# A change to a kernel

A Trainium2 kernel in Tile for eight cores. Each change is traced through the code before it is run; then its result is given, and at the end why.

## The inputs

From the reference program:

~~~python
D_MODEL = 1024
BATCH = 1
SEQ = 512
DEPTH = 2
CHUNK = 64
Q_BLOCK = 128
HEAD_DIM = 64
D_MIX = D_MODEL
A_HEADS = 6
A_LEFT_CHUNKS = 8
A_REL_MAX = 128
A_NUM_REL = CHUNK + A_REL_MAX
B_HEADS = 5
IDX_HEADS = 8
IDX_DIM = 32
TOPK_MAX = 256
C_HEADS = 5
C_Q_RANK = 384
C_KV_RANK = 256
C_NOPE = 64
C_ROPE = 32
C_V = 64
D_FF = 2816
ROPE_THETA = 10000.0
EPS = 1e-6
NEG = -1e30
A_W = A_HEADS * HEAD_DIM
B_W = B_HEADS * HEAD_DIM
C_W = C_HEADS * C_V
IN_SIZES = (A_W, A_W, A_W, B_W, B_W, B_W, IDX_HEADS * IDX_DIM, IDX_DIM, IDX_HEADS,
            C_Q_RANK, C_KV_RANK, C_ROPE)
D_IN = 3 * A_W + 3 * B_W + IDX_HEADS * IDX_DIM + IDX_DIM + IDX_HEADS + C_Q_RANK + C_KV_RANK + C_ROPE
kernel_name = "hybrid_streaming_chunkattn_dsa_mla_macaron"
_drawn_inputs = setup_float32
def setup_float32(seed: int = 0) -> dict:
    key = jax.random.key(0)
    ks = jax.random.split(key, 20)
    f32 = jnp.float32
    def nrm(k, shape, scale):
        return jax.random.normal(k, shape, f32) * scale
    def gain(k, n):
        return 1.0 + 0.02 * jax.random.normal(k, (DEPTH, n), f32)
    return {
        "x": jax.random.normal(ks[0], (BATCH, SEQ, D_MODEL), f32),
        "ffn1_norm": gain(ks[1], D_MODEL),
        "ffn1_w_gate": nrm(ks[2], (DEPTH, D_MODEL, D_FF), D_MODEL ** -0.5),
        "ffn1_w_up": nrm(ks[3], (DEPTH, D_MODEL, D_FF), D_MODEL ** -0.5),
        "ffn1_w_down": nrm(ks[4], (DEPTH, D_FF, D_MODEL), D_FF ** -0.5),
        "mix_norm": gain(ks[5], D_MODEL),
        "w_in": nrm(ks[6], (DEPTH, D_MODEL, D_IN), D_MODEL ** -0.5),
        "a_rel_bias": nrm(ks[7], (DEPTH, A_HEADS, A_NUM_REL), 0.1),
        "c_q_norm": gain(ks[8], C_Q_RANK),
        "c_kv_norm": gain(ks[9], C_KV_RANK),
        "c_w_uq": nrm(ks[10], (DEPTH, C_Q_RANK, C_HEADS * (C_NOPE + C_ROPE)), C_Q_RANK ** -0.5),
        "c_w_ukv": nrm(ks[11], (DEPTH, C_KV_RANK, C_HEADS * (C_NOPE + C_V)), C_KV_RANK ** -0.5),
        "w_out": nrm(ks[12], (DEPTH, D_MIX, D_MODEL), D_MIX ** -0.5),
        "ffn2_norm": gain(ks[13], D_MODEL),
        "ffn2_w_gate": nrm(ks[14], (DEPTH, D_MODEL, D_FF), D_MODEL ** -0.5),
        "ffn2_w_up": nrm(ks[15], (DEPTH, D_MODEL, D_FF), D_MODEL ** -0.5),
        "ffn2_w_down": nrm(ks[16], (DEPTH, D_FF, D_MODEL), D_FF ** -0.5),
        "final_norm": 1.0 + 0.02 * jax.random.normal(ks[17], (D_MODEL,), f32),
    }
def setup_float32(seed=0):
    import zlib
    import numpy as np
    out = dict(_drawn_inputs(seed))
    spreads = {}
    factors = {'ffn1_norm': 3.369,
     'mix_norm': 3.299,
     'a_rel_bias': 5.274,
     'c_q_norm': 8.0,
     'c_kv_norm': 8.0,
     'ffn2_norm': 4.291,
     'final_norm': 2.871}
    for name, (base, spread) in spreads.items():
        noise = np.random.default_rng([zlib.crc32(name.encode()), seed]).standard_normal(out[name].shape)
        drawn = base * np.exp(spread * noise) if base else spread * noise
        out[name] = __import__('jax').numpy.asarray(drawn.astype(out[name].dtype))
    for name, factor in factors.items():
        out[name] = (out[name] * factor).astype(out[name].dtype)
    return out
def setup_inputs():
    return {k: jnp.asarray(v).astype(jnp.bfloat16) for k, v in setup_float32(0).items()}
~~~

## The kernel

This version passes the check below. Parts that the changes do not touch are left out, as marked.

~~~python
import numpy as np
import ml_dtypes
import concourse.bass as bass
from concourse import mybir
F16 = mybir.dt.float16
F32 = mybir.dt.float32
BF = mybir.dt.bfloat16
ACT = mybir.ActivationFunctionType
ALU = mybir.AluOpType
AX = mybir.AxisListType
PSUM = bass.MemoryType.PSUM
G8 = [list(range(8))]
ALL = ("core_a", "core_b", "hbm")
EPS = 1e-6
NSTEP = 19
def input_shard_spec():
    return {
        "ffn1_w_gate": (None, None, ALL),
        "ffn1_w_up": (None, None, ALL),
        "ffn1_w_down": (None, ALL, None),
        "ffn2_w_gate": (None, None, ALL),
        "ffn2_w_up": (None, None, ALL),
        "ffn2_w_down": (None, ALL, None),
    }
# ... lines 25 to 28 left out
    def rope_tab(d):
        inv = np.float32(10000.0) ** (-np.arange(0, d, 2, dtype=np.float32) / np.float32(d))
        ang = (pos[:, None] * inv[None, :]).astype(np.float32)
        rows = np.arange(128) % d % (d // 2)
        return np.cos(ang)[:, rows].T, np.sin(ang)[:, rows].T
# ... lines 34 to 37 left out
    def rperm(d):
        m = np.zeros((128, 128), np.float32)
        h = d // 2
        for o in range(128):
            i = o % d
            if i < h:
                m[o + h, o] = -1.0
            else:
                m[o - h, o] = 1.0
        return m
# ... lines 48 to 71 left out
def kernel(tc, ins, outs):
    nc = tc.nc
    V, S, P, GP = nc.vector, nc.scalar, nc.tensor, nc.gpsimd
    tabs = {k: nc.inline_tensor(v, name="tab_" + k) for k, v in _tables().items()}
    from contextlib import ExitStack
    with ExitStack() as es:
        cpool = es.enter_context(tc.tile_pool(name="const", bufs=1))
        wpool = es.enter_context(tc.tile_pool(name="ffw", bufs=2))
        apool = es.enter_context(tc.tile_pool(name="atw", bufs=1))
        spool = es.enter_context(tc.tile_pool(name="sb", bufs=1))
        tpool = es.enter_context(tc.tile_pool(name="tmp", bufs=1))
        t2pool = es.enter_context(tc.tile_pool(name="tmp2", bufs=2))
        t3pool = es.enter_context(tc.tile_pool(name="tmp3", bufs=3))
        fpool = es.enter_context(tc.tile_pool(name="tmpf", bufs=5))
        ps = es.enter_context(tc.tile_pool(name="ps", bufs=6, space=PSUM))
        pm = es.enter_context(tc.tile_pool(name="pm", bufs=2, space=PSUM))
        def acc():
            return ps.tile([128, 512], F32, name="acc")
        def sm():
            return pm.tile([128, 512], F32, name="sm")
        es.enter_context(tc.manual_schedule(engines={mybir.EngineType.PE, mybir.EngineType.Activation, mybir.EngineType.DVE}))
        cb = cpool.tile([128, 768], BF, name="cb")
        S.dma_start(out=cb[:], in_=tabs["cb"][:, :])
        idb, jjb, twob, oneb = (cb[:, i * 128:(i + 1) * 128] for i in range(4))
        msel = cb[:, 512:768]
        X4 = spool.tile([128, 4, 1024], BF, name="b2")
# ... lines 98 to 100 left out
        gst = cpool.tile([66, 128], BF, name="gst")
# ... lines 102 to 113 left out
        cf = cpool.tile([128, 448], F32, name="cf")
        GP.dma_start(out=cf[:], in_=tabs["cf"][:, :])
        r64, r32, ii2, onef = cf[:, 0:128], cf[:, 128:256], cf[:, 256:320], cf[:, 320:448]
        idh = cpool.tile([128, 128], F16, name="idh")
        ffw, attw = {}, {}
        pend = []
        issued = []
        DEP = mybir.DependencyInfo(mybir.DependencyClass.Sync, mybir.DependencyReason.DATA)
        OUTST = 3
        def later(out, in_):
            pend.append((out, in_))
        def pump(n, after=None):
            for i in range(min(n, len(pend))):
                out, in_ = pend.pop(0)
                d = nc.sync.dma_start(out=out, in_=in_)
                if after is not None:
                    tc.add_manual_dep(d.ins, after.ins.name, DEP, reason="prefetch window")
                if len(issued) >= OUTST:
                    tc.add_manual_dep(d.ins, issued[-OUTST].ins.name, DEP, reason="few prefetches in flight")
                issued.append(d)
        def plan_ffn(l, which):
            g = wpool.tile([128, 8, 352], BF, name="wg")
            u = wpool.tile([128, 8, 352], BF, name="wu")
            d = wpool.tile([128, 3, 1024], BF, name="wd")
            wg_, wu_ = ins[which + "_w_gate"], ins[which + "_w_up"]
            for a, b_ in ((0, 4), (4, 8)):
                for t, w_ in ((g, wg_), (u, wu_)):
                    later(t[:, a:b_, :], w_[l, a * 128:b_ * 128].rearrange("(k p) f -> p k f", p=128))
            wdn = ins[which + "_w_down"][l]
            later(d[:, 0:2, :], wdn[0:256, :].rearrange("(k p) f -> p k f", p=128))
            later(d[0:96, 2, :], wdn[256:352, :])
            ffw[l, which] = (g, u, d)
        def plan_att(l):
            wt = apool.tile([128, 8, 3080], BF, name="win")
            for c0, c1 in ((1152, 3080), (0, 1152)):
                for k in range(8):
                    later(wt[:, k, c0:c1], ins["w_in"][l, k * 128:(k + 1) * 128, c0:c1])
            w = [wt[:, k, :] for k in range(8)]
            uq = apool.tile([128, 3, 480], BF, name="uq")
            ukv = apool.tile([128, 2, 640], BF, name="ukv")
            later(uq[:], ins["c_w_uq"][l].rearrange("(k p) f -> p k f", p=128))
            later(ukv[:], ins["c_w_ukv"][l].rearrange("(k p) f -> p k f", p=128))
            attw[l] = [w, wt, uq, ukv]
        def plan_wo(l):
            wo = apool.tile([128, 8, 1024], BF, name="wo")
            for t in range(0, 8, 2):
                later(wo[:, t:t + 2, :], ins["w_out"][l, t * 128:(t + 2) * 128].rearrange("(k p) f -> p k f", p=128))
            attw[l].append(wo)
        def repl_att(l):
            w, wt, uq, ukv = attw[l]
            wrep = apool.tile([128, 8, 2, 4, 32], BF, name="wrep")
            uqn = apool.tile([128, 3, 5, 64], BF, name="uqn")
            ukn = apool.tile([128, 2, 5, 64], BF, name="ukn")
            uqr = apool.tile([128, 3, 5, 4, 32], BF, name="uqr")
            for i, c in ((0, 2368), (1, 3048)):
                GP.tensor_copy(wrep[:, :, i, :, :], wt[:, :, c:c + 32].unsqueeze(2).to_broadcast([128, 8, 4, 32]))
            GP.tensor_copy(ukn[:], ukv[:].rearrange("p k (h c) -> p k h c", c=128)[:, :, :, 0:64])
            uqv = uq[:].rearrange("p k (h c) -> p k h c", c=96)
            GP.tensor_copy(uqn[:], uqv[:, :, :, 0:64])
            for k in range(3):
                GP.tensor_copy(uqr[:, k], uqv[:, k, :, 64:96].unsqueeze(2).to_broadcast([128, 5, 4, 32]))
            attw[l] = [w, wrep, uqn, uqr, ukn, ukv]
        plan_ffn(0, "ffn1")
        pump(2)
        xtok = spool.tile([64, 1024], BF, name="tok")
        nc.sync.dma_start(out=xtok[:], in_=ins["x"][0, bass.ds(pid * 64, 64), :])
        pump(4)
        nc.sync.dma_start(out=idh[:], in_=tabs["ch"][:, :])
        ropet = cpool.tile([128, 4, 64], F32, name="ropet")
        nc.sync.dma_start(out=ropet[:], in_=tabs["rope"][bass.ds(pid, 1)].rearrange("o p a b -> (o p) a b"))
        maskt = cpool.tile([128, 512], BF, name="maskt")
        nc.sync.dma_start(out=maskt[:], in_=tabs["mask"][bass.ds(pid, 1)].rearrange("o p a -> (o p) a"))
        toep = cpool.tile([96, 2, 576], BF, name="toep")
        nc.sync.dma_start(out=toep[:], in_=tabs["toep"][bass.ds(pid, 1)].rearrange("o p a b -> (o p) a b"))
        brow = cpool.tile([12, 192], BF, name="brow")
        nc.sync.dma_start(out=brow[:], in_=ins["a_rel_bias"][:, :, :].rearrange("l h r -> (l h) r"))
        p2 = cpool.tile([64, NSTEP + 1], F32, name="p2")
        nc.sync.dma_start(out=p2[:], in_=tabs["p2"][:, :])
        hot = cpool.tile([128, 1], F32, name="hot")
        V.memset(hot[:], 0.0)
        S.activation(hot[:], hot[:], ACT.Exp)
        gps = pm.tile([128, 66], BF, name="sm")
        P.transpose(gps[:], gst[:], idb[0:66, 0:66])
        gains = cpool.tile([128, 66], F32, name="gains")
        V.tensor_copy(gains[:], gps[:])
        def gain(nm, l):
            r0, n = goff[nm]
            return gains[:, r0 + l * n: r0 + (l + 1) * n]
        HI0 = spool.tile([128, 8, 512], BF, name="b0")
        LO0 = spool.tile([128, 8, 512], BF, name="b1")
        g0 = gain("ffn1_norm", 0)
        for k in range(8):
            tp = ps.tile([128, 512], BF, name="acc")
# ... lines 207 to 210 left out
        xT = spool.tile([128, 8, 64], F32, name="xT")
        def load_residual():
            xps = pm.tile([128, 8, 64], BF, name="sm")
            for k in range(8):
                P.transpose(xps[:, k, :], xtok[:, k * 128:(k + 1) * 128], idb[0:64, 0:64])
            V.tensor_copy(xT[:], xps[:])
            S.activation(sq[:], xT[:], ACT.Square)
        mhalf = cpool.tile([64, 2], F32, name="mhalf")
        GP.memset(mhalf[:], -0.5)
        mone = cpool.tile([128, 1], F32, name="mone")
        GP.memset(mone[:], -1.0)
        rv = cpool.tile([64, 1], F32, name="rv")
        GP.memset(rv[:], 1.0)
        GR = cpool.tile([128, 8, 64], F32, name="GR")
        sq = cpool.tile([128, 8, 64], F32, name="sq")
        QD = cpool.tile([128, 2, 8, 128], F16, name="QD")
        GP.memset(QD[:], 0.0)
        QI = cpool.tile([128, 2, 8, 64], F16, name="QI")
        GP.memset(QI[:], 0.0)
        XB = cpool.tile([128, 6, 64], F32, name="XB")
        GP.memset(XB[:], 0.0)
        bT = cpool.tile([96, 2, 12], BF, name="bT")
        edr = nc.dram_tensor("edr", [12, 576], BF)
        biases = {}
        def build_bias():
            bps = pm.tile([96, 2, 12], BF, name="sm")
            for i in range(2):
                P.transpose(bps[:, i, :], brow[:, i * 96:(i + 1) * 96], idb[0:12, 0:12])
            V.tensor_copy(bT[:], bps[:])
            ev = fpool.tile([12, 576], BF, name="f2k")
            for c0, c1 in ((0, 288), (288, 576)):
                p_ = sm()
                for i in range(2):
                    P.matmul(p_[0:12, 0:288], lhsT=bT[:, i, :], rhs=toep[:, i, c0:c1], start=(i == 0), stop=(i == 1))
                V.tensor_copy(ev[:, c0:c1], p_[0:12, 0:288])
            GP.dma_start(out=edr[:, :], in_=ev[:])
        def load_bias(l):
            bt = cpool.tile([128, 3, 512], BF, name="bias")
            base = edr[:, :]
            for t in range(3):
                for g in range(2):
                    hrow = l * 6 + 2 * t + g
                    src = bass.AP(base.tensor, hrow * 576, [[1, 64], [1, 512]])
                    S.dma_start(out=bt[g * 64:(g + 1) * 64, t, :], in_=src)
            GP.tensor_tensor(bt[:], bt[:], maskt[:].unsqueeze(1).to_broadcast([128, 3, 512]), op=ALU.add)
            biases[l] = bt
        PC = ((0, 5), (5, 8))
        def piece(flat, pc):
            a, b_ = pc
            return flat[:, a * 512:b_ * 512].rearrange("p (r k t) -> p r k t", r=8, t=64)
        def flat3(v4):
            return v4.rearrange("p r k t -> p r (k t)")
        def exchange(*jobs):
            with tc.collective(replica_groups=G8, shared_outs=[j[0] for j in jobs], sems=len(jobs)) as cc:
                for (o, i, kw), sem in zip(jobs, cc.sems):
                    inc = cc.remote_dma_broadcast_einops(o, i, remote_sem=sem, **kw)
                    cc.wait_inc(sem, inc, acquire=[o])
        def warm(n, after=None):
            p_ = sm()
            if after is not None:
                P.matmul(p_[0:1, 0:1], lhsT=after, rhs=after, start=True, stop=True)
            for _ in range(n):
                P.matmul(p_[:], lhsT=idb, rhs=cb[:, 0:512], start=True, stop=True)
        AG = dict(repeat="R p c -> S p R c")
        state = {}
        def start_norm(precise):
            state["hi"] = tpool.tile([128, 8, 64], F16, name="nhi8")
            state["lo"] = tpool.tile([128, 8, 64], F16, name="nlo8") if precise else None
        def norm_piece(pc):
            a, b_ = pc
            hi, lo = state["hi"], state["lo"]
            if lo is None:
                V.tensor_tensor(hi[:, a:b_, :], xT[:, a:b_, :], GR[:, a:b_, :], op=ALU.mult)
            else:
                xg = fpool.tile([128, b_ - a, 64], F32, name="f2k")
                V.tensor_tensor(xg[:], xT[:, a:b_, :], GR[:, a:b_, :], op=ALU.mult)
                S.copy(hi[:, a:b_, :], xg[:])
                V.tensor_tensor(lo[:, a:b_, :], xg[:], hi[:, a:b_, :], op=ALU.subtract)
            S.activation(sq[:, a:b_, :], xT[:, a:b_, :], ACT.Square)
        def rs_a():
            p_ = sm()
            for k in range(8):
                P.matmul(p_[0:64, 0:1], lhsT=sq[:, k, :], rhs=onef[:, 0:1], start=(k == 0), stop=(k == 7))
            vv = tpool.tile([64, 2], F32, name="nv")
            V.tensor_scalar(vv[:, 0:1], p_[0:64, 0:1], 1.0 / 1024, EPS, op0=ALU.mult, op1=ALU.add)
            V.tensor_scalar(vv[:, 1:2], vv[:, 0:1], rv[:], None, op0=ALU.mult)
            pw_ = tpool.tile([64, 2], F32, name="nrs")
            GP.tensor_tensor(pw_[:], vv[:], mhalf[:], op=ALU.pow)
            V.reciprocal(rv[:], vv[:, 0:1])
            return pw_
        def rs_b(pw_, nxt):
            dr = tpool.tile([64, 2, 64], F32, name="ndr")
            for i in range(2):
                V.tensor_scalar(dr[:, i, :], ii2[0:64, :], pw_[:, i:i + 1], None, op0=ALU.mult)
            p2_ = sm()
            P.matmul(p2_[:, 0:128], lhsT=onef[0:64, :], rhs=dr[:], start=True, stop=True)
            rc = tpool.tile([128, 2, 64], F32, name="rc")
            V.tensor_copy(rc[:], p2_[:, 0:128].rearrange("p (a b) -> p a b", b=64))
            GP.tensor_tensor(GR[:], gain(*nxt).unsqueeze(2).to_broadcast([128, 8, 64]),
                             rc[:, 0, :].unsqueeze(1).to_broadcast([128, 8, 64]), op=ALU.mult)
            return rc
        def ffn(l, which, precise, nxt, nxt_precise, npre=0, mid=None, late=None):
            wg, wu, wd = ffw[l, which]
            MS = (128, 128, 96)
            if precise:
                rhs = [[HI0[:, k, :] for k in range(8)], [LO0[:, k, :] for k in range(8)]]
            else:
                ht = spool.tile([128, 4096], F16, name="b0")
                hi = state["hi"]
                warm(6)
                exchange(*[(flat3(piece(ht, pc)), hi[:, pc[0]:pc[1], :].rearrange("p a b -> p (a b)"), AG) for pc in PC])
                rhs = [[piece(ht, pc)[:, :, k - pc[0], :] for pc in PC for k in range(*pc)]]
            np_ = len(rhs)
            G, U, acts = [], [], []
            CBs = []
            def silu(f):
                M = MS[f]
                CB = CBs[0]
                gs = fpool.tile([128, 512], F32, name="f2k")
                V.tensor_tensor(gs[0:M, :], G[f][0:M, :], CB[0:M], op=ALU.mult)
                th = fpool.tile([128, 512], F32, name="f2k")
                S.activation(th[0:M, :], gs[0:M, :], ACT.Tanh, scale=0.5)
                us = fpool.tile([128, 512], F32, name="f2k")
                V.tensor_tensor(us[0:M, :], U[f][0:M, :], CB[0:M], op=ALU.mult)
                V.scalar_tensor_tensor(gs[0:M, :], th[0:M, :], 1.0, gs[0:M, :], op0=ALU.add, op1=ALU.mult)
                hi = spool.tile([128, 512], F16, name=f"ah{f}")
                if precise:
                    V.tensor_tensor(us[0:M, :], gs[0:M, :], us[0:M, :], op=ALU.mult)
                    S.copy(hi[0:M, :], us[0:M, :])
                    lo = spool.tile([128, 512], F16, name=f"al{f}")
                    V.tensor_tensor(lo[0:M, :], us[0:M, :], hi[0:M, :], op=ALU.subtract)
                    acts.append((hi, lo))
                else:
                    V.tensor_tensor(hi[0:M, :], gs[0:M, :], us[0:M, :], op=ALU.mult)
                    acts.append((hi,))
            def gates(f, ks, i):
                for w, o in ((wg, G[f]), (wu, U[f])):
                    for k in ks:
                        mm = P.matmul(o[0:MS[f], :], lhsT=w[:, k, f * 128:f * 128 + MS[f]], rhs=rhs[i][k],
                                      start=(i == 0 and k == 0), stop=(i == np_ - 1 and k == 7))
                return mm
            if precise:
                load_residual()
            else:
                pw_ = rs_a()
                rc = rs_b(pw_, nxt)
            for f in range(3):
                G.append(acc())
                U.append(acc())
                if precise:
                    for k in range(8):
                        for i in range(2):
                            mm = gates(f, (k,), i)
                        if f == 0 and k == 4:
                            pw_ = rs_a()
                    if f == 0:
                        rc = rs_b(pw_, nxt)
                else:
                    mm = gates(f, range(*PC[0]), 0)
                    mm = gates(f, range(*PC[1]), 0)
                if f == 0:
                    CBt = spool.tile([128, 8, 64], F32, name="CB")
                    exchange((CBt[:], rc[:, 1, :], AG))
                    CBs.append(CBt[:].rearrange("p r t -> p (r t)"))
                    pump(npre, mm)
                if f == 1:
                    if mid is not None:
                        mid()
                    silu(0)
            silu(1)
            silu(2)
            pcs = ((0, 3), (3, 6), (6, 8)) if precise else PC
            yp = [spool.tile([128, 4096], F16, name=f"b{2 + i}") for i in range(np_)]
            yr = [spool.tile([128, 4096], F16, name=f"b{i}") for i in range(np_)]
            ys = {}
            def down(dt, fs):
                if dt not in ys:
                    ys[dt] = acc()
                y = ys[dt]
                for f in fs:
                    for j, a in enumerate(acts[f]):
                        P.matmul(y[:], lhsT=wd[0:MS[f], f, dt * 128:(dt + 1) * 128], rhs=a[0:MS[f], :],
                                 start=(f == 0 and j == 0), stop=(f == 2 and j == np_ - 1))
                if 2 not in fs:
                    return
                yv = y[:].rearrange("p (r t) -> p r t", r=8)
                pc = [c_ for c_ in pcs if c_[0] <= dt < c_[1]][0]
                dst = piece(yp[0], pc)[:, :, dt - pc[0], :]
                if dt % 2 == 0 or precise:
                    S.copy(dst, yv)
                else:
                    V.tensor_copy(dst, yv)
                if precise:
                    V.tensor_tensor(piece(yp[1], pc)[:, :, dt - pc[0], :], yv, dst, op=ALU.subtract)
            for dt in range(4):
                down(dt, (0, 1))
            for dt in range(4):
                down(dt, (2,))
            for dt in range(4, 8):
                down(dt, (0, 1, 2))
            if late is not None:
                late()
            exchange(*[(flat3(piece(yr[i], pc)), flat3(piece(yp[i], pc)), dict(rearrange="R p S c -> S p R c"))
                       for pc in pcs for i in range(np_)])
            start_norm(nxt_precise)
            warm(4)
            for pc in pcs:
                y = sm()
                n = 0
# ... lines 420 to 428 left out
        def attn(l, precise, nxt):
# ... lines 430 to 433 left out
            def proj(out, col):
                n = 0
                for p_ in hs:
                    for k in range(8):
                        P.matmul(out, lhsT=col(w[k]) if not isinstance(col, int) else wrep[:, k, col].rearrange("p a b -> p (a b)"), rhs=p_[:, k, :], start=(n == 0), stop=(n == 8 * nh - 1))
                        n += 1
            def cols(a, n=128):
                return lambda t: t[:, a:a + n]
            def b64(v, n):
                return v.unsqueeze(1).to_broadcast([v.shape[0], n, 64])
            def r64v(p_, n):
                return p_[:, 0:n * 64].rearrange("p (a b) -> p a b", b=64)
            def rot(x, nt, rm, ci, defer=False):
                p_ = sm()
                P.matmul(p_[:, 0:nt * 64], lhsT=rm, rhs=x, start=True, stop=True)
                t1 = fpool.tile([128, 8, 64], F32, name="f2k")
                GP.tensor_tensor(t1[:, 0:nt, :], x, b64(ropet[:, ci, :], nt), op=ALU.mult)
                def second():
                    t2 = fpool.tile([128, 8, 64], F32, name="f2k")
                    V.tensor_tensor(t2[:, 0:nt, :], r64v(p_, nt), b64(ropet[:, ci + 1, :], nt), op=ALU.mult)
                    return t1, t2
                return second if defer else second()
# ... lines 456 to 460 left out
            rc = rs_b(pw_, nxt)
# ... lines 462 to 473 left out
            xi = fpool.tile([128, 4, 64], F32, name="f2k")
            V.tensor_tensor(xi[:], r64v(pI, 4), b64(cb_, 4), op=ALU.mult)
            second = rot(xi[:], 4, r32, 2, True)
            kts = spool.tile([128, 8, 64], F16, name="ah0")
# ... lines 478 to 481 left out
            cb8 = tpool.tile([128, 64], F32, name="cb8")
            GP.tensor_scalar(cb8[:], cb_, 0.125, None, op0=ALU.mult)
            iw = tpool.tile([128, 4], F32, name="iw")
            V.tensor_copy(iw[0:64, :], pw[0:64, 0:8:2])
            V.tensor_copy(iw[64:128, :], pw[64:128, 1:8:2])
            ri = fpool.tile([128, 4, 64], F32, name="f2k")
            V.tensor_tensor(ri[:], t1[:, 0:4, :], t2[:, 0:4, :], op=ALU.add)
            NI = 2 if precise else 1
            rh = spool.tile([128, 2, 4, 64], F16, name="al0")
            ksrc = spool.tile([128, 3, 64], F16, name="ksrc")
            S.copy(rh[:, 0], ri[:])
            S.copy(ksrc[:, 0:3:2, :], ri[:, 2:4, :])
            if precise:
                V.tensor_tensor(rh[:, 1], ri[:], rh[:, 0], op=ALU.subtract)
                V.tensor_copy(ksrc[:, 1, :], rh[:, 1, 2, :])
                V.tensor_copy(ksrc[64:96, 2, :], rh[64:96, 1, 3, :])
            else:
                V.tensor_copy(ksrc[:, 1, :], rh[:, 0, 2, :])
            KX = spool.tile([128, 3072], F16, name="b2")
            KI = KX[:, 0:1536].rearrange("p (r a b) -> p r a b", r=8, a=3)
            KR = KI[:, :, 2, :]
            KL = KX[:, 1536:3072].rearrange("p (r b) -> p r b", r=8)
            exchange((KX[:, 0:1536].rearrange("p (r b) -> p r b", r=8), ksrc[:].rearrange("p a b -> p (a b)"), AG))
            for j in range(4):
                sl = slice(32 * j, 32 * j + 32)
                for q_ in range(NI):
                    (V if (q_ + j) % 2 else GP).tensor_copy(QI[sl, q_, j::4, :], rh[sl, q_, 0:2, :])
            Dw = spool.tile([128, NI, 4, 64], F16, name="al2")
            for p4 in range(4):
                V.tensor_scalar(Dw[:, 0, p4, :], ii2, iw[:, p4:p4 + 1], None, op0=ALU.mult)
                if precise:
                    V.scalar_tensor_tensor(Dw[:, 1, p4, :], ii2, iw[:, p4:p4 + 1], Dw[:, 0, p4, :], op0=ALU.mult, op1=ALU.subtract)
            for i in (0, 1, 2):
# ... lines 515 to 520 left out
            vs = spool.tile([64, 1024], F16, name="tok")
# ... lines 522 to 526 left out
            KT = spool.tile([128, 4096], F16, name="b1")
            KTa = KT[:, 0:1536].rearrange("p (r b) -> p r b", r=8)
            KTb = KT[:, 1536:4096].rearrange("p (r b) -> p r b", r=8)
            KTav = KTa.rearrange("p r (t k) -> p r t k", k=64)
            KTbv = KTb.rearrange("p r (t k) -> p r t k", k=64)
            VT = spool.tile([128, 4, 1024], F16, name="b0")
            TV = dict(repeat="R (a b) c -> S (R a) b c", sizes=dict(a=16, b=4))
            exchange((KTa, kts[:, 0:3, :].rearrange("p a b -> p (a b)"), AG), (VT[:, :, 0:704], vs[:, 0:704], TV))
# ... lines 535 to 537 left out
            def dots(p4):
                pd = acc()
                for n, (qa, ka) in enumerate(terms):
                    P.matmul(pd[:], lhsT=QI[:, qa, 2 * p4:2 * p4 + 2, :], rhs=KI[:, :, ka, :], start=(n == 0), stop=(n == len(terms) - 1))
                rlu = fpool.tile([128, 2, 512], F16, name="f2k")
                S.activation(rlu[:, 0], pd[:], ACT.Relu)
                if precise:
                    V.scalar_tensor_tensor(rlu[:, 1], pd[:], 0.0, rlu[:, 0], op0=ALU.max, op1=ALU.subtract)
                return rlu
            def wsum(p4, rlu):
                for n, (a, b_) in enumerate(terms):
                    P.matmul(pS[0:64, :], lhsT=Dw[:, a, p4, :], rhs=rlu[:, b_], start=(p4 == 0 and n == 0),
                             stop=(p4 == 3 and n == len(terms) - 1))
# ... lines 551 to 557 left out
            def bisect():
                sS = spool.tile([64, 512], F32, name="CB")
                rmx = tpool.tile([64, 1], F32, name="rmx")
                lo_ = tpool.tile([64, NSTEP + 1], F32, name="lo_")
                b_ = tpool.tile([64, NSTEP + 1], F32, name="b_")
                g_ = tpool.tile([64, NSTEP + 1], F32, name="g_")
# ... lines 564 to 566 left out
                rng = tpool.tile([64, 1], F32, name="rng")
                V.tensor_tensor(rng[:], rmx[:], lo_[:, 0:1], op=ALU.subtract)
                st = tpool.tile([64, NSTEP + 1], F32, name="steps")
                V.tensor_scalar(st[:], p2[:], rng[:], None, op0=ALU.mult)
                mB = spool.tile([64, 512], BF, name="al1")
                cnt = tpool.tile([64, NSTEP], F32, name="cnt")
                yield None
                def col(t, i):
                    return t[:, i:i + 1]
# ... lines 576 to 590 left out
            def bis(n):
                r = None
                for _ in range(n):
                    r = next(gen, None)
                return r
            bis(2)
            sc_, pt_ = {}, {}
            oT = spool.tile([128, 8, 64], F16, name="ah1")
            banks = {}
            def scores_mm(t, last=True):
                s_ = acc()
                mm = []
                if t < 3:
                    mm.append((jjb, bias[:, t, :]))
                kt = KTav[:, :, t, :] if t < 3 else KTbv[:, :, t - 3, :]
                mm.append((QD[:, 0, t, :], kt))
                if precise and t >= 5:
                    mm.append((QD[:, 1, t, :], kt))
                    mm.append((QD[:, 0, t, :], KLv[:, :, t - 5, :]))
                if t >= 5:
                    mm.append((qr[0:KRR, 2 * t - 10:2 * t - 8, :], KR[0:KRR, :, :]))
                    mm.append((msel[0:1, 0:128] if t == 5 else msel[0:1, 128:256], maskt[0:1, :]))
                for n, (a, b_) in enumerate(mm):
                    mi = P.matmul(s_[:], lhsT=a, rhs=b_, start=(n == 0), stop=(t not in (3, 4, 5) and n == len(mm) - 1))
                banks[t] = s_
                return mi
            def smax(t):
                s_ = banks[t]
                nmx = t3pool.tile([128, 1], F32, name="nmx")
                V.tensor_reduce(nmx[:], s_[:], axis=AX.X, op=ALU.max, negate=True)
                pr = t3pool.tile([128, 512], F16, name="pr")
                den = t3pool.tile([128, 1], F32, name="den")
                S.activation(pr[:], s_[:], ACT.Exp, bias=nmx[:], accum_out=den[:])
                return pr, den
            def diag(pr, den, fast=False):
                rd = t3pool.tile([128, 1], F32, name="rd")
                if fast:
                    V.reciprocal(rd[:], den[:])
                else:
                    GP.tensor_tensor(rd[:], den[:], mone[:], op=ALU.pow)
                dg = t3pool.tile([128, 128], F16, name="dg")
                (V if fast else GP).tensor_scalar(dg[:], idh[:], rd[:], None, op0=ALU.mult)
                return pr, dg
            def transp(pr, dg):
                pt = acc()
                for b_ in range(4):
                    P.matmul(pt[:, b_ * 128:(b_ + 1) * 128], lhsT=pr[:, b_::4], rhs=dg[:], start=True, stop=True)
                pts = t2pool.tile([128, 4, 128], F16, name="pts")
                S.copy(pts[:], pt[:].rearrange("p (a b) -> p a b", b=128))
                return pts
            def values(t, pts):
                po = sm()
                for g in range(2):
                    for b_ in range(4):
                        P.matmul(po[64 * g:64 * g + 64, 0:64], lhsT=VT[:, b_, (2 * t + g) * 64:(2 * t + g + 1) * 64],
                                 rhs=pts[:, b_, 64 * g:64 * g + 64], start=(b_ == 0), stop=(b_ == 3))
                S.copy(oT[:, t, :], po[:, 0:64])
            def cproj(out, nk, col, parts):
                n = 0
                for p_ in parts:
                    for k in range(nk):
                        P.matmul(out, lhsT=col(k), rhs=p_[:, k, :], start=(n == 0), stop=(n == len(parts) * nk - 1))
                        n += 1
            def hd(wt, h0, n_):
                return lambda k: wt[:, k, h0:h0 + n_, :].rearrange("p h c -> p (h c)")
# ... lines 656 to 660 left out
            xc = tpool.tile([128, 5, 64], F32, name="xc")
            V.tensor_tensor(xc[:], r64v(pC, 5), b64(cb_, 5), op=ALU.mult)
            sqc = fpool.tile([128, 5, 64], F32, name="f2k")
# ... lines 664 to 676 left out
            vc2 = tpool.tile([64, 2], F32, name="vc2")
            V.tensor_scalar(vc2[:, 0:1], pn[0:64, 0:1], 1.0 / 256, EPS, op0=ALU.mult, op1=ALU.add)
            V.tensor_scalar(vc2[:, 1:2], pn[0:64, 1:2], 1.0 / 384, EPS, op0=ALU.mult, op1=ALU.add)
            rs2 = tpool.tile([64, 2], F32, name="rs2")
            GP.tensor_tensor(rs2[:], vc2[:], mhalf[:], op=ALU.pow)
            xg = fpool.tile([128, 5, 64], F32, name="f2k")
            for nm, a, b_ in (("c_kv_norm", 0, 2), ("c_q_norm", 2, 5)):
# ... lines 684 to 691 left out
            dr2 = tpool.tile([64, 2, 64], F32, name="dr2")
# ... lines 693 to 705 left out
            ch = tpool.tile([128, 5, 64], F16, name="ch")
            cl = tpool.tile([128, 5, 64], F16, name="cl") if precise else None
# ... lines 708 to 747 left out
            xr = fpool.tile([128, 5, 64], F32, name="f2k")
# ... lines 749 to 755 left out
            if precise:
                klo = spool.tile([128, 3, 64], F16, name="klo")
                GP.memset(klo[0:64, 0, :], 0.0)
                V.tensor_tensor(klo[64:128, 0, :], pKv[64:128, 0, :], kts[64:128, 5, :], op=ALU.subtract)
                V.tensor_tensor(klo[:, 1:3, :], pKv[:, 1:3, :], kts[:, 6:8, :], op=ALU.subtract)
            jobs = [(KTb, kts[:, 3:8, :].rearrange("p a b -> p (a b)"), AG)]
            if precise:
                jobs.append((KL, klo[:].rearrange("p a b -> p (a b)"), AG))
                KLv = KL.rearrange("p r (t k) -> p r t k", k=64)
            jobs.append((VT[:, :, 704:1024], vc, TV))
            exchange(*jobs)
# ... lines 767 to 786 left out
            qr = spool.tile([128, 6, 64], F16, name="ah2")
            GP.memset(qr[:, 0, :], 0.0)
            KRR = 96 if precise else 32
            GP.tensor_tensor(qr[:, 1:6, :], t1[:, 0:5, :], t2[:, 0:5, :], op=ALU.add)
            if precise:
                rr = fpool.tile([128, 5, 64], F32, name="f2k")
# ... lines 793 to 798 left out
            plan_wo(l)
            plan_ffn(l, "ffn2")
            pump(10, mi)
            pC_ = transp(*dC)
# ... lines 803 to 817 left out
            values(7, pE_)
            def out_mm(tiles, pc):
                pO = acc()
                for dt in range(*pc):
                    for t in tiles:
                        P.matmul(pO[:, (dt - pc[0]) * 64:(dt - pc[0] + 1) * 64], lhsT=wo[:, t, dt * 128:(dt + 1) * 128], rhs=oT[:, t, :],
                                 start=(t == tiles[0]), stop=(t == tiles[-1]))
                return pO
# ... lines 826 to 828 left out
            ss, ds = {}, {}
            for t in (3, 4, 5):
                P.matmul(banks[t][:], lhsT=idb[0:64, :] if t == 5 else twob[0:64, :], rhs=mB[:], start=False, stop=True)
            pO1 = out_mm((0, 1, 2, 6, 7), (0, 8))
            ss[3] = smax(3)
# ... lines 834 to 846 left out
            for pc in PC:
                pO = out_mm((3, 4, 5), pc)
                xv = xT[:, pc[0]:pc[1], :]
                V.tensor_tensor(xv, xv, r64v(pO, pc[1] - pc[0]), op=ALU.add)
                norm_piece(pc)
        plan_att(0)
        ffn(0, "ffn1", True, ("mix_norm", 0), True, 18, build_bias, lambda: load_bias(0))
        repl_att(0)
        attn(0, True, ("ffn2_norm", 0))
        plan_ffn(1, "ffn1")
        plan_att(1)
        ffn(0, "ffn2", False, ("ffn1_norm", 1), False, 12)
        ffn(1, "ffn1", False, ("mix_norm", 1), False, 18, None, lambda: load_bias(1))
        repl_att(1)
        attn(1, False, ("ffn2_norm", 1))
        ffn(1, "ffn2", False, ("final_norm", 0), False)
        yt = pm.tile([64, 8, 128], F16, name="sm")
        for k in range(8):
            P.transpose(yt[:, k, :], state["hi"][:, k, :], idh[:])
        pw_ = rs_a()
        yo = spool.tile([64, 1024], BF, name="tok")
        S.activation(yo[:], yt[:].rearrange("p a b -> p (a b)"), ACT.Copy, scale=pw_[:, 1:2])
        YO = spool.tile([128, 4, 1024], BF, name="b3")
        exchange((YO[:], yo[:], dict(repeat="R (a b) c -> S (R a) b c", sizes=dict(a=16, b=4))))
        nc.sync.dma_start(out=outs[0][0].rearrange("(p b) c -> p b c", b=4), in_=YO[:])
~~~

## The check

Each version is built for the chip and then run in the instruction-level simulator with its race detector on. The run must end, and the outputs must be finite and agree with the reference within bounds. A version can fail by a data race, a semaphore race, a deadlock, NaN or inf, wrong values, a read of memory that it has not written, or a refusal by the build. The simulator fills memory that was never written with NaN and refuses most reads of bytes that still belong to an earlier tile. Tile gives a tile its slot at its first write; tiles of one tag take their slots in the order in which the code first writes them, while other ready work may be reordered; a deadlock over slots is found when the kernel is built.

## Change 1, to the kernel above

~~~diff
--- before.py
+++ after.py
@@ -89,7 +89,7 @@
             return ps.tile([128, 512], F32, name="acc")
         def sm():
             return pm.tile([128, 512], F32, name="sm")
-        es.enter_context(tc.manual_schedule(engines={mybir.EngineType.PE, mybir.EngineType.Activation, mybir.EngineType.DVE}))
+        es.enter_context(tc.manual_schedule(engines={mybir.EngineType.PE, mybir.EngineType.Activation, mybir.EngineType.DVE, mybir.EngineType.Pool}))
         cb = cpool.tile([128, 768], BF, name="cb")
         S.dma_start(out=cb[:], in_=tabs["cb"][:, :])
         idb, jjb, twob, oneb = (cb[:, i * 128:(i + 1) * 128] for i in range(4))
@@ -167,12 +167,17 @@
             uqr = apool.tile([128, 3, 5, 4, 32], BF, name="uqr")
             for i, c in ((0, 2368), (1, 3048)):
                 GP.tensor_copy(wrep[:, :, i, :, :], wt[:, :, c:c + 32].unsqueeze(2).to_broadcast([128, 8, 4, 32]))
+            attw[l] = [w, wrep, uqn, uqr, ukn, ukv]
+            state["uq"] = uq
+        def repl_c(l):
+            w, wrep, uqn, uqr, ukn, ukv = attw[l]
             GP.tensor_copy(ukn[:], ukv[:].rearrange("p k (h c) -> p k h c", c=128)[:, :, :, 0:64])
-            uqv = uq[:].rearrange("p k (h c) -> p k h c", c=96)
-            GP.tensor_copy(uqn[:], uqv[:, :, :, 0:64])
+            GP.tensor_copy(uqn[:], state["uq"][:].rearrange("p k (h c) -> p k h c", c=96)[:, :, :, 0:64])
+        def repl_q(l):
+            w, wrep, uqn, uqr, ukn, ukv = attw[l]
+            uqv = state["uq"][:].rearrange("p k (h c) -> p k h c", c=96)
             for k in range(3):
                 GP.tensor_copy(uqr[:, k], uqv[:, k, :, 64:96].unsqueeze(2).to_broadcast([128, 5, 4, 32]))
-            attw[l] = [w, wrep, uqn, uqr, ukn, ukv]
         plan_ffn(0, "ffn1")
         pump(2)
         xtok = spool.tile([64, 1024], BF, name="tok")
@@ -252,7 +257,6 @@
                     hrow = l * 6 + 2 * t + g
                     src = bass.AP(base.tensor, hrow * 576, [[1, 64], [1, 512]])
                     S.dma_start(out=bt[g * 64:(g + 1) * 64, t, :], in_=src)
-            GP.tensor_tensor(bt[:], bt[:], maskt[:].unsqueeze(1).to_broadcast([128, 3, 512]), op=ALU.add)
             biases[l] = bt
         PC = ((0, 5), (5, 8))
         def piece(flat, pc):
@@ -260,11 +264,22 @@
             return flat[:, a * 512:b_ * 512].rearrange("p (r k t) -> p r k t", r=8, t=64)
         def flat3(v4):
             return v4.rearrange("p r k t -> p r (k t)")
-        def exchange(*jobs):
-            with tc.collective(replica_groups=G8, shared_outs=[j[0] for j in jobs], sems=len(jobs)) as cc:
-                for (o, i, kw), sem in zip(jobs, cc.sems):
-                    inc = cc.remote_dma_broadcast_einops(o, i, remote_sem=sem, **kw)
-                    cc.wait_inc(sem, inc, acquire=[o])
+        class Exchange:
+            def __init__(self, *outs_):
+                self.outs = outs_
+                self.cm = tc.collective(replica_groups=G8, shared_outs=list(outs_), sems=len(outs_))
+                self.cc = self.cm.__enter__()
+            def send(self, *jobs):
+                for o, (i, kw), sem in zip(self.outs, jobs, self.cc.sems):
+                    inc = self.cc.remote_dma_broadcast_einops(o, i, remote_sem=sem, **kw)
+                    self.cc.wait_inc(sem, inc, acquire=[o])
+                self.cm.__exit__(None, None, None)
+        def open_ag():
+            state["ht"] = spool.tile([128, 4096], F16, name="b1")
+            state["ex"] = Exchange(*[flat3(piece(state["ht"], pc)) for pc in PC])
+        def open_x1():
+            state["KX"] = spool.tile([128, 3072], F16, name="b2")
+            state["ex"] = Exchange(state["KX"][:, 0:1536].rearrange("p (r b) -> p r b", r=8))
         def warm(n, after=None):
             p_ = sm()
             if after is not None:
@@ -298,7 +313,7 @@
             GP.tensor_tensor(pw_[:], vv[:], mhalf[:], op=ALU.pow)
             V.reciprocal(rv[:], vv[:, 0:1])
             return pw_
-        def rs_b(pw_, nxt):
+        def rs_b(pw_):
             dr = tpool.tile([64, 2, 64], F32, name="ndr")
             for i in range(2):
                 V.tensor_scalar(dr[:, i, :], ii2[0:64, :], pw_[:, i:i + 1], None, op0=ALU.mult)
@@ -306,19 +321,19 @@
             P.matmul(p2_[:, 0:128], lhsT=onef[0:64, :], rhs=dr[:], start=True, stop=True)
             rc = tpool.tile([128, 2, 64], F32, name="rc")
             V.tensor_copy(rc[:], p2_[:, 0:128].rearrange("p (a b) -> p a b", b=64))
+            return rc
+        def next_gain(rc, nxt):
             GP.tensor_tensor(GR[:], gain(*nxt).unsqueeze(2).to_broadcast([128, 8, 64]),
                              rc[:, 0, :].unsqueeze(1).to_broadcast([128, 8, 64]), op=ALU.mult)
-            return rc
-        def ffn(l, which, precise, nxt, nxt_precise, npre=0, mid=None, late=None):
+        def ffn(l, which, precise, nxt, nxt_precise, npre=0, mid=None, late=None, opener=None):
             wg, wu, wd = ffw[l, which]
             MS = (128, 128, 96)
             if precise:
                 rhs = [[HI0[:, k, :] for k in range(8)], [LO0[:, k, :] for k in range(8)]]
             else:
-                ht = spool.tile([128, 4096], F16, name="b0")
+                ht = state["ht"]
                 hi = state["hi"]
-                warm(6)
-                exchange(*[(flat3(piece(ht, pc)), hi[:, pc[0]:pc[1], :].rearrange("p a b -> p (a b)"), AG) for pc in PC])
+                state["ex"].send(*[(hi[:, pc[0]:pc[1], :].rearrange("p a b -> p (a b)"), AG) for pc in PC])
                 rhs = [[piece(ht, pc)[:, :, k - pc[0], :] for pc in PC for k in range(*pc)]]
             np_ = len(rhs)
             G, U, acts = [], [], []
@@ -343,6 +358,11 @@
                 else:
                     V.tensor_tensor(hi[0:M, :], gs[0:M, :], us[0:M, :], op=ALU.mult)
                     acts.append((hi,))
+            def factors(rc):
+                CBt = spool.tile([128, 8, 64], F32, name="CB")
+                Exchange(CBt[:]).send((rc[:, 1, :], AG))
+                CBs.append(CBt[:].rearrange("p r t -> p (r t)"))
+                next_gain(rc, nxt)
             def gates(f, ks, i):
                 for w, o in ((wg, G[f]), (wu, U[f])):
                     for k in ks:
@@ -352,8 +372,11 @@
             if precise:
                 load_residual()
             else:
+                warm(2)
                 pw_ = rs_a()
-                rc = rs_b(pw_, nxt)
+                warm(3)
+                rc = rs_b(pw_)
+                factors(rc)
             for f in range(3):
                 G.append(acc())
                 U.append(acc())
@@ -363,16 +386,18 @@
                             mm = gates(f, (k,), i)
                         if f == 0 and k == 4:
                             pw_ = rs_a()
+                        if f < 2 and k % 2 == 1:
+                            pump(3, mm)
                     if f == 0:
-                        rc = rs_b(pw_, nxt)
+                        rc = rs_b(pw_)
+                        factors(rc)
                 else:
                     mm = gates(f, range(*PC[0]), 0)
+                    if f < 2:
+                        pump((npre + 3) // 4, mm)
                     mm = gates(f, range(*PC[1]), 0)
-                if f == 0:
-                    CBt = spool.tile([128, 8, 64], F32, name="CB")
-                    exchange((CBt[:], rc[:, 1, :], AG))
-                    CBs.append(CBt[:].rearrange("p r t -> p (r t)"))
-                    pump(npre, mm)
+                    if f < 2:
+                        pump((npre + 3) // 4, mm)
                 if f == 1:
                     if mid is not None:
                         mid()
@@ -402,6 +427,7 @@
                     V.tensor_copy(dst, yv)
                 if precise:
                     V.tensor_tensor(piece(yp[1], pc)[:, :, dt - pc[0], :], yv, dst, op=ALU.subtract)
+            ex = Exchange(*[flat3(piece(yr[i], pc)) for pc in pcs for i in range(np_)])
             for dt in range(4):
                 down(dt, (0, 1))
             for dt in range(4):
@@ -410,8 +436,9 @@
                 down(dt, (0, 1, 2))
             if late is not None:
                 late()
-            exchange(*[(flat3(piece(yr[i], pc)), flat3(piece(yp[i], pc)), dict(rearrange="R p S c -> S p R c"))
-                       for pc in pcs for i in range(np_)])
+            ex.send(*[(flat3(piece(yp[i], pc)), dict(rearrange="R p S c -> S p R c")) for pc in pcs for i in range(np_)])
+            if opener is not None:
+                opener()
             start_norm(nxt_precise)
             warm(4)
             for pc in pcs:
@@ -458,7 +485,7 @@
             pI = acc()
             proj(pI[:, 0:64], cols(2112))
             proj(pI[:, 64:128], cols(2240))
-            rc = rs_b(pw_, nxt)
+            rc = rs_b(pw_)
             proj(pI[:, 128:192], 0)
             proj(pI[:, 192:256], 1)
             pw = acc()
@@ -497,15 +524,17 @@
                 V.tensor_copy(ksrc[64:96, 2, :], rh[64:96, 1, 3, :])
             else:
                 V.tensor_copy(ksrc[:, 1, :], rh[:, 0, 2, :])
-            KX = spool.tile([128, 3072], F16, name="b2")
+            KX = state["KX"]
             KI = KX[:, 0:1536].rearrange("p (r a b) -> p r a b", r=8, a=3)
             KR = KI[:, :, 2, :]
             KL = KX[:, 1536:3072].rearrange("p (r b) -> p r b", r=8)
-            exchange((KX[:, 0:1536].rearrange("p (r b) -> p r b", r=8), ksrc[:].rearrange("p a b -> p (a b)"), AG))
+            state["ex"].send((ksrc[:].rearrange("p a b -> p (a b)"), AG))
             for j in range(4):
                 sl = slice(32 * j, 32 * j + 32)
                 for q_ in range(NI):
                     (V if (q_ + j) % 2 else GP).tensor_copy(QI[sl, q_, j::4, :], rh[sl, q_, 0:2, :])
+            next_gain(rc, nxt)
+            repl_c(l)
             Dw = spool.tile([128, NI, 4, 64], F16, name="al2")
             for p4 in range(4):
                 V.tensor_scalar(Dw[:, 0, p4, :], ii2, iw[:, p4:p4 + 1], None, op0=ALU.mult)
@@ -531,7 +560,11 @@
             KTbv = KTb.rearrange("p r (t k) -> p r t k", k=64)
             VT = spool.tile([128, 4, 1024], F16, name="b0")
             TV = dict(repeat="R (a b) c -> S (R a) b c", sizes=dict(a=16, b=4))
-            exchange((KTa, kts[:, 0:3, :].rearrange("p a b -> p (a b)"), AG), (VT[:, :, 0:704], vs[:, 0:704], TV))
+            Exchange(KTa, VT[:, :, 0:704]).send((kts[:, 0:3, :].rearrange("p a b -> p (a b)"), AG), (vs[:, 0:704], TV))
+            repl_q(l)
+            for t in range(3):
+                V.tensor_tensor(bias[:, t, :], bias[:, t, :], maskt[:], op=ALU.add)
+            KLv = KL.rearrange("p r (t k) -> p r t k", k=64)
             pS = acc()
             pds = []
             terms = [(0, 0), (1, 0), (0, 1)] if precise else [(0, 0)]
@@ -677,6 +710,7 @@
             vc2 = tpool.tile([64, 2], F32, name="vc2")
             V.tensor_scalar(vc2[:, 0:1], pn[0:64, 0:1], 1.0 / 256, EPS, op0=ALU.mult, op1=ALU.add)
             V.tensor_scalar(vc2[:, 1:2], pn[0:64, 1:2], 1.0 / 384, EPS, op0=ALU.mult, op1=ALU.add)
+            x3 = Exchange(*([KTb] + ([KL] if precise else []) + [VT[:, :, 704:1024]]))
             rs2 = tpool.tile([64, 2], F32, name="rs2")
             GP.tensor_tensor(rs2[:], vc2[:], mhalf[:], op=ALU.pow)
             xg = fpool.tile([128, 5, 64], F32, name="f2k")
@@ -758,12 +792,8 @@
                 GP.memset(klo[0:64, 0, :], 0.0)
                 V.tensor_tensor(klo[64:128, 0, :], pKv[64:128, 0, :], kts[64:128, 5, :], op=ALU.subtract)
                 V.tensor_tensor(klo[:, 1:3, :], pKv[:, 1:3, :], kts[:, 6:8, :], op=ALU.subtract)
-            jobs = [(KTb, kts[:, 3:8, :].rearrange("p a b -> p (a b)"), AG)]
-            if precise:
-                jobs.append((KL, klo[:].rearrange("p a b -> p (a b)"), AG))
-                KLv = KL.rearrange("p r (t k) -> p r t k", k=64)
-            jobs.append((VT[:, :, 704:1024], vc, TV))
-            exchange(*jobs)
+            x3.send(*([(kts[:, 3:8, :].rearrange("p a b -> p (a b)"), AG)] + ([(klo[:].rearrange("p a b -> p (a b)"), AG)] if precise else [])
+                      + [(vc, TV)]))
             dB = diag(*sB)
             for g in range(2):
                 sl = slice(64 * g, 64 * g + 64)
@@ -798,7 +828,9 @@
             mi = scores_mm(6)
             plan_wo(l)
             plan_ffn(l, "ffn2")
-            pump(10, mi)
+            if l == 0:
+                plan_ffn(1, "ffn1")
+            pump(13, mi)
             pC_ = transp(*dC)
             scores_mm(7)
             bis(1)
@@ -826,6 +858,7 @@
             wo = attw[l][-1]
             bis(NSTEP)
             mB = got[0]
+            open_ag()
             ss, ds = {}, {}
             for t in (3, 4, 5):
                 P.matmul(banks[t][:], lhsT=idb[0:64, :] if t == 5 else twob[0:64, :], rhs=mB[:], start=False, stop=True)
@@ -849,23 +882,26 @@
                 xv = xT[:, pc[0]:pc[1], :]
                 V.tensor_tensor(xv, xv, r64v(pO, pc[1] - pc[0]), op=ALU.add)
                 norm_piece(pc)
+        def late(l):
+            pump(99)
+            load_bias(l)
+            repl_att(l)
+        def open_out():
+            state["YO"] = spool.tile([128, 4, 1024], BF, name="b3")
+            state["ex"] = Exchange(state["YO"][:])
         plan_att(0)
-        ffn(0, "ffn1", True, ("mix_norm", 0), True, 18, build_bias, lambda: load_bias(0))
-        repl_att(0)
+        ffn(0, "ffn1", True, ("mix_norm", 0), True, 18, build_bias, lambda: late(0), open_x1)
         attn(0, True, ("ffn2_norm", 0))
-        plan_ffn(1, "ffn1")
         plan_att(1)
-        ffn(0, "ffn2", False, ("ffn1_norm", 1), False, 12)
-        ffn(1, "ffn1", False, ("mix_norm", 1), False, 18, None, lambda: load_bias(1))
-        repl_att(1)
+        ffn(0, "ffn2", False, ("ffn1_norm", 1), False, 12, None, None, open_ag)
+        ffn(1, "ffn1", False, ("mix_norm", 1), False, 18, None, lambda: late(1), open_x1)
         attn(1, False, ("ffn2_norm", 1))
-        ffn(1, "ffn2", False, ("final_norm", 0), False)
+        ffn(1, "ffn2", False, ("final_norm", 0), False, 0, None, None, open_out)
         yt = pm.tile([64, 8, 128], F16, name="sm")
         for k in range(8):
             P.transpose(yt[:, k, :], state["hi"][:, k, :], idh[:])
         pw_ = rs_a()
         yo = spool.tile([64, 1024], BF, name="tok")
         S.activation(yo[:], yt[:].rearrange("p a b -> p (a b)"), ACT.Copy, scale=pw_[:, 1:2])
-        YO = spool.tile([128, 4, 1024], BF, name="b3")
-        exchange((YO[:], yo[:], dict(repeat="R (a b) c -> S (R a) b c", sizes=dict(a=16, b=4))))
-        nc.sync.dma_start(out=outs[0][0].rearrange("(p b) c -> p b c", b=4), in_=YO[:])
+        state["ex"].send((yo[:], dict(repeat="R (a b) c -> S (R a) b c", sizes=dict(a=16, b=4))))
+        nc.sync.dma_start(out=outs[0][0].rearrange("(p b) c -> p b c", b=4), in_=state["YO"][:])
~~~

### Trace

1. Hunks in order.
- `manual_schedule`: adds Pool to PE, Activation and DVE.
- `repl_att` keeps the `wrep` copies; `repl_c` takes `ukn`/`uqn`, `repl_q` takes `uqr`; `state["uq"]` carries `uq`.
- `load_bias` loses the Pool mask add.
- `exchange` becomes `Exchange` (open, then `send`); `open_ag` puts `ht` in `b1`, `open_x1` puts `KX` in `b2`.
- `rs_b` loses the `GR` write; `next_gain` has it.
- `ffn`: `ht` from state, `warm(6)` becomes `warm(2)` plus `warm(3)`, `factors` does the `CB` exchange and `next_gain`, and pumps are split.
- `ffn`: the `yr` collective opens before `down`; `opener` runs after its send.
- `attn`: `KX` from state; `next_gain`, `repl_c`, `repl_q` placed later; three DVE mask adds; `KLv` defined early; `x3` opened early.
- `attn`: pump 13, `plan_ffn(1,"ffn1")` moved in, `open_ag` after `bis(NSTEP)`.
- Driver: `late`, `open_out`, `YO` opened early in `b3`.

2. Pool in code order. Can Pool wait on something behind itself? A data wait points to earlier code. A slot wait could point forward if an old tile's last reader stood later. The new Pool copies write `wrep`, `ukn`, `uqn`, `uqr`, one buffer each; layer 1 first writes them in `late(1)` or `attn(1)`, after every `attn(0)` reader. The `f2k` (5 slots) and `dg` (3 slots) sequences keep their printed order. Part of the softmax pipeline (lines 767 to 786, 793 to 798, 803 to 817 and 834 to 846) is left out, so a Pool-written `dg` cannot be counted through there. No printed line gives a cycle.

3. `open_ag` in attention: is `b1` still live? `KT` is in `b1` and its readers are `scores_mm`. Immediately after `open_ag()` the code runs `P.matmul(banks[t][:], ..., start=False, stop=True)` for t = 3, 4, 5, so these banks were started earlier; 6 and 7 are printed earlier, and `values(7, pE_)` has run. The remaining work reads `VT`, in `b0`. The old `ht` was in `b0`, so opening that early would have waited for `values(3..5)` behind it. The tag change to `b1` removes that forward wait. Then `ffn` opens `yr` in `b0` only after attention, when `VT` is finished. This closes by the tag in `open_ag`.

4. The other openings.
- Precise `yr` takes `b0`, `b1`, held by `HI0`, `LO0`; all `gates` come before `ex = Exchange(...)`. `yp` takes `b2`, `b3`, disjoint from it.
- Plain `yr` is `b0`, `yp` is `b2`, while `ht` is in `b1`: no overlap, and the next `open_ag` follows all gates that read the old `ht`.
- `open_x1` takes `b2`, held by `yp`, whose last reader is `ex.send`, one line earlier. The reduction reads `yr`, not `yp`.
- `open_out` takes `b3`; its previous tile was the precise `yp[1]`, long sent.
Every forward wait checked has an earlier releaser.

5. Are two collectives open together, so that a semaphore is met by another's increments? `ex` for `yr` spans `down` and `late`, which holds `pump`, `load_bias`, `repl_att`: no exchange. `x1` spans the reduction and the attention head until `state["ex"].send((ksrc...))`; the printed lines have none between. `x3` opens after the `KTa`/`VT` send and sends before `open_ag`. `open_ag` is followed by a send at the top of `ffn`, before `factors`. `open_out` is followed only by the last norm and its send. The openings do not nest in the printed lines, and `state["ex"]` is never overwritten unsent.

6. Pairing in `send`, which zips outs, jobs and sems. Precise `x3`: outs `KTb, KL, VT[704:1024]`, jobs `kts[3:8], klo, vc`: 3 and 3. Plain: 2 and 2. `yr` precise: 3 pieces times 2, both lists looping `pc` then `i`: 6 and 6. Plain: 2 and 2. `ht`: 2 pieces, 2 jobs. Each wait carries the `inc` of its own job and `acquire=[o]`.

7. `x3` while `KTa`, `KI` and `VT[:, :, 0:704]` are read: does the remote data touch them? `KTb` is columns 1536:4096 against 0:1536; `KL` is 1536:3072 of `KX` against 0:1536; `VT` columns 704:1024 start past the first send. Disjoint bytes. `KL` is read through `KLv` only for t ≥ 5 in precise. Its definition moved before first use, and the plain path merely forms a view.

8. `bias`: the Pool add is gone, and `V.tensor_tensor(bias[:, t, :], bias[:, t, :], maskt[:])` runs for t = 0, 1, 2. Is `bias` bound there? Its assignment is unprinted. The old code used it in `scores_mm`; the three omitted lines after the `KTa` exchange are the diff's context (`pS`, `pds`, `terms`), so it is not there, but lines 430 to 433 at the head of `attn` can hold it. Each third is added once per layer, before any `scores_mm`. Both inputs are BF in SBUF and start at partition 0, so the different-quadrant hang in the Trainium skill's VectorE page does not apply. The sum and its rounding to BF are the old ones.

9. `attw` shapes. `repl_att` leaves 6 entries; `repl_c` and `repl_q` unpack 6 and both precede `plan_wo`, which appends the seventh. `ukn`, `uqn` and `uqr` are written before the latent projections, which need `ch` and stand below. `uq(0)` is last read in `repl_q(0)`; `plan_att(1)` follows `attn(0)`, and `state["uq"]` changes only in `late(1)`.

10. Pump counts. Start: 6 of 6 by `pump(2)` and `pump(4)`. `plan_att(0)` adds 16 + 2 = 18; the precise loop offers 2 × 4 × 3 = 24, so all 18 go out before `late(0)` copies from `wt`. `attn(0)`: 4 + 6 + 6 = 16, 13 issued, 3 remain, all of `ffn(1,"ffn1")`. With `plan_att(1)`: 21. `ffn(0,"ffn2")` issues 4 × (15 // 4 = 3) = 12, the 3 first; 9 remain. `ffn(1,"ffn1")` offers 4 × (21 // 4 = 5) = 20. `attn(1)`: 10, all issued. No weight is read before its load is issued. `wpool` has 2 slots: `ffn(1,"ffn1")` reuses that of `ffn(0,"ffn1")`, finished.

11. `GR`, `rc` and `CB`. In `ffn`, `next_gain` precedes the closing norm; in `attn` it stands after the `KX` send and before `norm_piece`. No printed line reads `GR` between `rs_b` and it. `rc` has one slot and no second `rs_b` intervenes. `CBt` moves earlier in the plain path: the previous holder `sS` is finished once `mB` exists, and the other holder, the earlier `CBt`, is read by `silu` of a finished `ffn`.

12. PSUM. `warm(2)`, `rs_a`, `warm(3)`, `rs_b` take `sm` slots in turn (2 slots). Each result is copied out by DVE in code order before its slot is needed again, and warm tiles need no reader. No Pool operand is in PSUM: `pw_`, `rc`, `uq` and `ukv` are SBUF. No tile grows, so space stands.

13. Weighing. Nothing printed yields a race, cycle or unwritten read. The riskiest new access is the early remote write into `ht`, closed by `state["ht"] = spool.tile(..., name="b1")`, after the last score matmul and clear of `VT`. Residual risk is Pool's fixed order through unprinted softmax and rotation lines, where a slot cycle would be a build-time deadlock. The forecast is a pass.

Verdict before the run: it passes the check (chance of passing: 75 in 100).

### Result

The version passed the check.

## Why change 1 passed

A near version read memory that it had not written, or went out of bounds:

~~~text
concourse.bass_interp.WorkerFailure: Worker process crashed during simulation: 1 (exit code 1), 5 (exit code 1), 6 (exit code 1), 7 (exit code 1), 8 (exit code 1)
Worker 1 raised RuntimeError: Attempt to read data for sbuf tensor ukv_248 (id: 36) accessed memory that's uninitialized
(The other workers' errors are in this exception's `raised`, and on stderr.)
~~~

From that version to this one:

~~~diff
--- before.py
+++ after.py
@@ -388,5 +388,5 @@
                             pw_ = rs_a()
                         if f < 2 and k % 2 == 1:
-                            pump(2, mm)
+                            pump(3, mm)
                     if f == 0:
                         rc = rs_b(pw_)
@@ -884,4 +884,5 @@
                 norm_piece(pc)
         def late(l):
+            pump(99)
             load_bias(l)
             repl_att(l)
~~~

The weak place is the prefetch list. `plan_att(0)` queues 16 `win` pieces, then `uq`, then `ukv`: 18 loads. The precise `ffn` pumps on odd `k` for `f < 2`, which is 8 calls. With `pump(3, mm)` they can issue 24, so all 18 are out after the sixth call. `pump(99)` in `late` would drain any rest and here finds none.

The near version had `pump(2, mm)` and no `pump(99)`: 8 × 2 = 16. The two left were `uq` and `ukv`. Its next printed pump is in `attn(0)`, after `repl_c`, whose first copy, into `ukn`, reads `ukv` before `uq` is touched. That matches the message, which names `ukv_248` as uninitialized; the message does not name the layer, but the counts do: in the near version 2 + 16 − 13 = 5 loads remain after `attn(0)`, `plan_att(1)` makes 23, 12 go out in `ffn(0, "ffn2")`, and the 11 left fit in the 20 of `ffn(1, "ffn1")`, so only layer 0 reads `ukv` unloaded. Either differing hunk alone would issue both loads in time (not run).

The rule comes from the code: a load exists only once `pump` calls `dma_start`. `later` merely appends to `pend`, so no dependency can make a read wait for it.

Layer 1 holds too. After `attn(0)` 3 loads remain, `plan_att(1)` makes 21, `ffn(0, "ffn2")` issues 12, and the remaining 9 fit in the 20 that `ffn(1, "ffn1")` offers.

The trace in hindsight. The forecast was right. Step 10 decided the risk that the near version shows: its counts 24 against 18, then 16, 13, 3, 21, 12, 9 and 20 all recount correctly. Step 13 ranked the early write into `ht` as riskiest, whereas the failure next door lay in the load counts of step 10. Steps 2, 8 and 11 rested partly on left-out lines: the softmax pipeline on Pool, the binding of `bias`, and the last reader of `sS`. The pass settles for the simulator that no slot cycle was found in building and that `bias` was bound before the mask adds. It settles nothing about a chip.

To carry over. Where loads are queued and issued in batches, and a change re-spaces the batches or moves the readers, count loads issued against loads queued at each tile's first read, last-queued tiles included.
